# Whole two-layer network in hand-synchronised engine streams: weight ring with hi/lo float32r split, SwiGLU blocks, relative-bias attention, stick-breaking attention, layer norms

A Trainium2 kernel in raw Bass, reviewed for correctness before it was run.

## The reference

~~~python
import math
import jax, jax.numpy as jnp
from jax import lax
import numpy as np
D_MODEL = 1024
BATCH = 1
SEQ = 256
DEPTH = 2
CHUNK = 64
N_MIXERS = 2
N_HEADS_A = 16
HEAD_DIM_A = D_MODEL // N_HEADS_A
LEFT_CHUNKS = 8
BAND = (LEFT_CHUNKS + 1) * CHUNK
REL_CLIP = 128
N_HEADS_B = 16
HEAD_DIM_B = D_MODEL // N_HEADS_B
SB_BLOCK = 128
D_FF = 2816
ALPHA = (2.0 * DEPTH) ** 0.25
BETA = (8.0 * DEPTH) ** -0.25
LN_EPS = 1e-5
N_A_LAYERS = (DEPTH + N_MIXERS - 1) // N_MIXERS
N_B_LAYERS = DEPTH // N_MIXERS
kernel_name = "hybrid_chunked_relbias_stickbreaking_macaron_deepnorm"
def layer_norm(x, g, b):
    xf = x.astype(jnp.float32)
    mu = jnp.mean(xf, axis=-1, keepdims=True)
    var = jnp.mean(jnp.square(xf - mu), axis=-1, keepdims=True)
    y = (xf - mu) * lax.rsqrt(var + LN_EPS)
    return (y * g.astype(jnp.float32) + b.astype(jnp.float32)).astype(x.dtype)
def swiglu(x, w_gate, w_up, w_down):
    return (jax.nn.silu(x @ w_gate) * (x @ w_up)) @ w_down
def rel_bias_band(rel_table):
    i = np.arange(CHUNK)[:, None]
    j = np.arange(BAND)[None, :]
    rel = (np.clip(i - j + LEFT_CHUNKS * CHUNK, -REL_CLIP, REL_CLIP) + REL_CLIP).astype(np.int32)
    return jnp.transpose(rel_table[rel], (2, 0, 1))
def chunked_rel_attention(x, w_qkv, w_o, rel_table):
    B, S, _ = x.shape
    n_chunks = S // CHUNK
    qkv = (x @ w_qkv).reshape(B, S, 3, N_HEADS_A, HEAD_DIM_A)
    q, k, v = qkv[:, :, 0], qkv[:, :, 1], qkv[:, :, 2]
    pad = LEFT_CHUNKS * CHUNK
    k_pad = jnp.pad(k, ((0, 0), (pad, 0), (0, 0), (0, 0)))
    v_pad = jnp.pad(v, ((0, 0), (pad, 0), (0, 0), (0, 0)))
    bias = rel_bias_band(rel_table).astype(jnp.float32)
    key_offset = jnp.arange(BAND) - pad
    scale = HEAD_DIM_A ** -0.5
    def one_chunk(c):
        start = c * CHUNK
        q_c = lax.dynamic_slice_in_dim(q, start, CHUNK, axis=1)
        k_c = lax.dynamic_slice_in_dim(k_pad, start, BAND, axis=1)
        v_c = lax.dynamic_slice_in_dim(v_pad, start, BAND, axis=1)
        s = jnp.einsum('bqhd,bkhd->bhqk', q_c, k_c,
                       preferred_element_type=jnp.float32) * scale + bias
        valid = (start + key_offset) >= 0
        s = jnp.where(valid[None, None, None, :], s, -jnp.inf)
        p = jax.nn.softmax(s, axis=-1).astype(v_c.dtype)
        return jnp.einsum('bhqk,bkhd->bqhd', p, v_c)
    out = lax.map(one_chunk, jnp.arange(n_chunks))
    out = jnp.transpose(out, (1, 0, 2, 3, 4)).reshape(B, S, D_MODEL)
    return out @ w_o
def stick_breaking_attention(x, w_qkv, w_o):
    B, S, _ = x.shape
    qkv = (x @ w_qkv).reshape(B, S, 3, N_HEADS_B, HEAD_DIM_B)
    q, k, v = qkv[:, :, 0], qkv[:, :, 1], qkv[:, :, 2]
    scale = HEAD_DIM_B ** -0.5
    outs = []
    for blk in range(S // SB_BLOCK):
        q0 = blk * SB_BLOCK
        kv_len = q0 + SB_BLOCK
        q_b = q[:, q0:kv_len]
        k_b = k[:, :kv_len]
        v_b = v[:, :kv_len]
        z = jnp.einsum('bqhd,bkhd->bhqk', q_b, k_b,
                       preferred_element_type=jnp.float32) * scale
        t_pos = q0 + jnp.arange(SB_BLOCK)[:, None]
        s_pos = jnp.arange(kv_len)[None, :]
        causal = s_pos < t_pos
        log_beta = jnp.where(causal, jax.nn.log_sigmoid(z), -jnp.inf)
        log_1m_beta = jnp.where(causal, jax.nn.log_sigmoid(-z), 0.0)
        stick = lax.cumsum(log_1m_beta, axis=log_1m_beta.ndim - 1, reverse=True) - log_1m_beta
        a = jnp.exp(log_beta + stick).astype(v_b.dtype)
        outs.append(jnp.einsum('bhqk,bkhd->bqhd', a, v_b))
    out = jnp.concatenate(outs, axis=1).reshape(B, S, D_MODEL)
    return out @ w_o
def setup_inputs(seed: int = 0) -> dict:
    key = jax.random.key(seed)
    ks = jax.random.split(key, 16)
    d_sc = D_MODEL ** -0.5
    f_sc = D_FF ** -0.5
    x = jax.random.normal(ks[0], (BATCH, SEQ, D_MODEL), jnp.float32)
    def qkv_weights(k, n):
        kq, kk, kv = jax.random.split(k, 3)
        wq = jax.random.normal(kq, (n, D_MODEL, D_MODEL), jnp.float32) * d_sc
        wk = jax.random.normal(kk, (n, D_MODEL, D_MODEL), jnp.float32) * d_sc
        wv = jax.random.normal(kv, (n, D_MODEL, D_MODEL), jnp.float32) * (d_sc * BETA)
        return jnp.concatenate([wq, wk, wv], axis=-1)
    w_qkv_a = qkv_weights(ks[1], N_A_LAYERS)
    w_o_a = jax.random.normal(ks[2], (N_A_LAYERS, D_MODEL, D_MODEL), jnp.float32) * (d_sc * BETA)
    rel_bias = jax.random.normal(ks[3], (2 * REL_CLIP + 1, N_HEADS_A), jnp.float32) * 0.5
    w_qkv_b = qkv_weights(ks[4], N_B_LAYERS)
    w_o_b = jax.random.normal(ks[5], (N_B_LAYERS, D_MODEL, D_MODEL), jnp.float32) * (d_sc * BETA)
    ffn_w_gate = jax.random.normal(ks[6], (DEPTH, 2, D_MODEL, D_FF), jnp.float32) * d_sc
    ffn_w_up = jax.random.normal(ks[7], (DEPTH, 2, D_MODEL, D_FF), jnp.float32) * d_sc
    ffn_w_down = jax.random.normal(ks[8], (DEPTH, 2, D_FF, D_MODEL), jnp.float32) * (f_sc * BETA)
    ln_g = 1.0 + 0.02 * jax.random.normal(ks[9], (DEPTH, 3, D_MODEL), jnp.float32)
    ln_b = 0.02 * jax.random.normal(ks[10], (DEPTH, 3, D_MODEL), jnp.float32)
    return {"x": x, "w_qkv_a": w_qkv_a, "w_o_a": w_o_a, "rel_bias": rel_bias,
            "w_qkv_b": w_qkv_b, "w_o_b": w_o_b, "ffn_w_gate": ffn_w_gate,
            "ffn_w_up": ffn_w_up, "ffn_w_down": ffn_w_down, "ln_g": ln_g, "ln_b": ln_b}
def reference(x, w_qkv_a, w_o_a, rel_bias, w_qkv_b, w_o_b, ffn_w_gate, ffn_w_up,
              ffn_w_down, ln_g, ln_b):
    for i in range(DEPTH):
        h = swiglu(x, ffn_w_gate[i, 0], ffn_w_up[i, 0], ffn_w_down[i, 0])
        x = layer_norm(ALPHA * x + 0.5 * h, ln_g[i, 0], ln_b[i, 0])
        j = i // N_MIXERS
        if i % N_MIXERS == 0:
            y = chunked_rel_attention(x, w_qkv_a[j], w_o_a[j], rel_bias)
        else:
            y = stick_breaking_attention(x, w_qkv_b[j], w_o_b[j])
        x = layer_norm(ALPHA * x + y, ln_g[i, 1], ln_b[i, 1])
        h = swiglu(x, ffn_w_gate[i, 1], ffn_w_up[i, 1], ffn_w_down[i, 1])
        x = layer_norm(ALPHA * x + 0.5 * h, ln_g[i, 2], ln_b[i, 2])
    return x
_drawn_inputs = setup_inputs
def setup_inputs(seed=0):
    import zlib
    import numpy as np
    out = dict(_drawn_inputs(seed))
    spreads = {}
    factors = {'rel_bias': 4.443}
    for name, (base, spread) in spreads.items():
        noise = np.random.default_rng([zlib.crc32(name.encode()), seed]).standard_normal(out[name].shape)
        drawn = base * np.exp(spread * noise) if base else spread * noise
        out[name] = __import__('jax').numpy.asarray(drawn.astype(out[name].dtype))
    for name, factor in factors.items():
        out[name] = (out[name] * factor).astype(out[name].dtype)
    return out
~~~

## The kernel

A first version; none has passed the check yet.

The kernel runs both layers in one launch with explicit semaphores. Weights stream through a four-slot ring; each unit is split into a float32r high part (ScalarE) and low part (VectorE), and three products recover near-fp32 matmuls. Attention works on head pairs while the next group's projections fill the PE. Relative bias is read from a table indexed by distance, and stick-breaking uses a reversed multiplicative scan. Layer norm is split over VectorE and GpSimd, with the 0.5 on the FFN branch folded into `2 * ALPHA` and `4 * EPS`.

~~~python
from contextlib import ExitStack
import concourse.bass as bass
from concourse import mybir
F32 = mybir.dt.float32
F32R = mybir.dt.float32r
ALU = mybir.AluOpType
ACT = mybir.ActivationFunctionType
AX_X = mybir.AxisListType.X
P = 128
SEQ, D, FF, HEADS, HD = 256, 1024, 2816, 16, 64
DEPTH = 2
ROWS = SEQ // P
KD = D // P
KF = FF // P
HALF = D // 2
CHUNK_F = 256
CHUNKS = FF // CHUNK_F
CLIP = 128
ATT_CHUNK = 64
GROUP = 4
GROUPS = HEADS // GROUP
PAIRS = HEADS // 2
SCALE = HD ** -0.5
ALPHA = (2.0 * DEPTH) ** 0.25
EPS = 1e-5
MASKED = -1e30
HELD = 3
RING = 4
UNITS_FFN = 2 * CHUNKS + KF // 2
UNITS_MIX = 4 * GROUPS
FFN_UNIT = [0, UNITS_FFN + UNITS_MIX, 2 * UNITS_FFN + UNITS_MIX, 3 * UNITS_FFN + 2 * UNITS_MIX]
MIX_UNIT = [UNITS_FFN, 3 * UNITS_FFN + UNITS_MIX]
UNITS = 4 * UNITS_FFN + 2 * UNITS_MIX
FFN_NORM = [0, 2, 3, 5]
MIX_NORM = [1, 4]
NORMS = 3 * DEPTH
NORM_UNIT = [MIX_UNIT[0], FFN_UNIT[1], FFN_UNIT[2], MIX_UNIT[1], FFN_UNIT[3], UNITS]
NORM_SCALE = [(2 * ALPHA, 4 * EPS), (ALPHA, EPS), (2 * ALPHA, 4 * EPS)] * DEPTH
KEYS = 384
SPANS = [(256, 384), (0, 256)]
DIAG = 128
def build(nc, x_in, w_qkv, w_o, rel_bias, w_gate, w_up, w_down, ln_g, ln_b, table, out):
    with ExitStack() as ctx:
        def sb(name, shape, dt=F32):
            return ctx.enter_context(nc.sbuf_tensor(name, shape, dt))
        def sem(name):
            return ctx.enter_context(nc.semaphore(name))
        raw = [sb(f"raw{s}", [P, 2048]) for s in range(RING)]
        w_hi = [sb(f"w_hi{s}", [P, 2048], F32R) for s in range(RING)]
        w_lo = [sb(f"w_lo{s}", [P, 2048], F32R) for s in range(RING)]
        x = sb("x", [P, ROWS, D])
        xT_hi = sb("xT_hi", [P, KD, SEQ], F32R)
        xT_lo = sb("xT_lo", [P, KD, SEQ], F32R)
        hT_hi = sb("hT_hi", [P, KF, SEQ], F32R)
        hT_lo = sb("hT_lo", [P, KF, SEQ], F32R)
        gate_act = sb("gate_act", [P, ROWS, CHUNK_F])
        hidden = sb("hidden", [P, ROWS, CHUNK_F])
        gain = sb("gain", [P, D])
        shift = sb("shift", [P, D])
        qT = [sb(f"qT{g}", [P, 2, SEQ]) for g in range(2)]
        kT = [sb(f"kT{g}", [P, 2, SEQ]) for g in range(2)]
        v = [sb(f"v{g}", [P, ROWS, GROUP * HD]) for g in range(2)]
        probs = [sb(f"probs{p}", [P, 2, KEYS]) for p in range(2)]
        stick = sb("stick", [P, 2, KEYS])
        probsT = sb("probsT", [P, 2, KEYS])
        rel = [sb(f"rel{p}", [P, 2, 2 * P]) for p in range(2)]
        ident = sb("ident", [P, P])
        restart = sb("restart", [P, KEYS])
        stats = sb("stats", [P, 2, 6])
        mean_var = sb("mean_var", [P, 2])
        var_eps = sb("var_eps", [P, 1])
        rstd = sb("rstd", [P, 1])
        power = sb("power", [P, 1])
        top = sb("top", [P, 2, 4])
        neg_top = sb("neg_top", [P, 2, 4])
        total = sb("total", [P, 2, 4])
        inv_total = sb("inv_total", [P, 2, 4])
        ones = probs[0][0:1, 1, 0:P]
        tab = probs[1][:, 0, 0:3 * HEADS].rearrange("p (t h) -> p t h", t=3)
        tab_row = probsT[0:HEADS, 0, 0:3 * P]
        psum = ctx.enter_context(nc.psum_tensor("psum", [P, 8, 512], F32))
        GU = [[psum[:, 0, :], psum[:, 1, :]], [psum[:, 2, :], psum[:, 3, :]]]
        TURN = psum[:, 4, :]
        Y = [[psum[:, 5, :], psum[:, 6, :]], [psum[:, 7, :], psum[:, 3, :]]]
        XT = [psum[:, 4, :], psum[:, 1, :]]
        SCORES = psum[:, 0:2, 0:KEYS]
        PROJ = psum[:, 2:4, 0:SEQ]
        HEADOUT = psum[:, 4, 0:SEQ]
        raw_loaded = [sem(f"raw_loaded{s}") for s in range(RING)]
        hi_done, lo_done, unit_used = sem("hi_done"), sem("lo_done"), sem("unit_used")
        x_loaded = sem("x_loaded")
        norm_loaded = sem("norm_loaded")
        xT_psum, xT_hi_done, xT_lo_done = sem("xT_psum"), sem("xT_hi_done"), sem("xT_lo_done")
        gu_done = sem("gu_done")
        silu_done, hidden_done = sem("silu_done"), sem("hidden_done")
        hT_psum, hT_hi_done, hT_lo_done = sem("hT_psum"), sem("hT_hi_done"), sem("hT_lo_done")
        y_done = sem("y_done")
        resid_done = sem("resid_done")
        stats_done, mean_done, eps_done = sem("stats_done"), sem("mean_done"), sem("eps_done")
        rstd_done, centred_done, gained_done, x_ready = (sem("rstd_done"), sem("centred_done"),
                                                         sem("gained_done"), sem("x_ready"))
        proj_done = sem("proj_done")
        proj_copied = sem("proj_copied")
        scores_done = sem("scores_done")
        biased_done, neg_top_done, exp_done, inv_done = (sem("biased_done"), sem("neg_top_done"),
                                                         sem("exp_done"), sem("inv_done"))
        sigmoid_done, masked_done, stick_done = sem("sigmoid_done"), sem("masked_done"), sem("stick_done")
        probs_ready, probsT_psum, probsT_done = sem("probs_ready"), sem("probsT_psum"), sem("probsT_done")
        headout_done, headout_hi, headout_lo = sem("headout_done"), sem("headout_hi"), sem("headout_lo")
        rel_loaded = [sem(f"rel_loaded{p}") for p in range(2)]
        tab_loaded, tab_psum, tab_copied, tab_stored = (sem("tab_loaded"), sem("tab_psum"),
                                                        sem("tab_copied"), sem("tab_stored"))
        const_set, const_ready = sem("const_set"), sem("const_ready")
        stored = sem("stored")
        block = ctx.enter_context(nc.Block())
        def as_gu(t):
            return t[:].rearrange("p (k n) -> p k n", k=KD // 2)
        def as_qkv(t):
            return t[:].rearrange("p (k n) -> p k n", k=KD)
        def as_rows(t):
            return t[:].rearrange("p (k n) -> p k n", k=2)
        def mixer_unit(u):
            return ("vqk"[u % 3], u // 3) if u < 3 * GROUPS else ("o", u - 3 * GROUPS)
        @block.sync
        def _(sp):
            def slot_free(n):
                sp.wait_ge(lo_done, n - RING + 1)
            def load_gate_up(f, c, n, slot, wait):
                for kh in range(2):
                    s = (slot + kh) % RING
                    if wait:
                        slot_free(n + kh)
                    dst = as_gu(raw[s])
                    for w, at in ((w_gate, 0), (w_up, CHUNK_F)):
                        src = w[f // 2, f % 2, kh * HALF:(kh + 1) * HALF, bass.ds(c * CHUNK_F, CHUNK_F)]
                        sp.dma_start(dst[:, :, at:at + CHUNK_F],
                                     src.rearrange("(k p) n -> p k n", p=P)).then_inc(raw_loaded[s], 16)
            def load_rows(w, k0, n):
                s = n % RING
                slot_free(n)
                for kk in range(2):
                    sp.dma_start(as_rows(raw[s])[:, kk, :],
                                 w[(k0 + kk) * P:(k0 + kk + 1) * P, :]).then_inc(raw_loaded[s], 16)
            def load_ffn(f):
                n0 = FFN_UNIT[f]
                for c in range(2):
                    load_gate_up(f, c, n0 + 2 * c, n0 + 2 * c, wait=n0 + 2 * c >= RING)
                with sp.Fori(1, CHUNKS // 2) as i:
                    for cc in range(2):
                        load_gate_up(f, i * 2 + cc, i * 4 + (n0 + 2 * cc), n0 + 2 * cc, wait=True)
                c = CHUNKS - 1
                load_gate_up(f, c, n0 + 2 * c, n0 + 2 * c, wait=True)
                for d in range(KF // 2):
                    load_rows(w_down[f // 2, f % 2], 2 * d, n0 + 2 * CHUNKS + d)
            def load_mixer(m):
                for u in range(UNITS_MIX):
                    n = MIX_UNIT[m] + u
                    what, g = mixer_unit(u)
                    if what == "o":
                        load_rows(w_o[m], 2 * g, n)
                        continue
                    s = n % RING
                    slot_free(n)
                    at = "qkv".index(what) * D + g * GROUP * HD
                    for kh in range(2):
                        src = w_qkv[m][kh * HALF:(kh + 1) * HALF, at:at + GROUP * HD]
                        sp.dma_start(as_qkv(raw[s])[:, kh * 4:kh * 4 + 4, :],
                                     src.rearrange("(k p) n -> p k n", p=P)).then_inc(raw_loaded[s], 16)
            for r in range(ROWS):
                sp.dma_start(x[:, r, :], x_in[0, r * P:(r + 1) * P, :]).then_inc(x_loaded, 16)
            for m in range(DEPTH):
                load_ffn(2 * m)
                load_mixer(m)
                load_ffn(2 * m + 1)
            for r in range(ROWS):
                sp.wait_ge(x_ready, (NORMS - 1) * ROWS + r + 1)
                sp.dma_start(out[0, r * P:(r + 1) * P, :], x[:, r, :]).then_inc(stored, 16)
            sp.wait_ge(stored, 16 * ROWS)
        @block.tensor
        def _(pe):
            def unit_ready(n):
                pe.wait_ge(lo_done, n + 1)
            def transpose_x(t, r):
                if t == 0:
                    pe.wait_ge(x_loaded, 16 * ROWS)
                else:
                    pe.wait_ge(x_ready, (t - 1) * ROWS + r + 1)
                for hb in range(2):
                    if r > 0:
                        pe.wait_ge(xT_lo_done, 4 * t + hb + 1)
                    for k in range(4):
                        kk = 4 * hb + k
                        last = pe.transpose(XT[hb][:, k * P:(k + 1) * P], x[:, r, kk * P:(kk + 1) * P], ident[:])
                    last.then_inc(xT_psum, 1)
            def xT_ready(t, r):
                pe.wait_ge(xT_lo_done, 4 * t + 2 * r + 2)
            def three(acc, st, mv, first, last):
                pe.matmul(acc, st[0], mv[0], start=first, stop=False)
                pe.matmul(acc, st[1], mv[0], start=False, stop=False)
                return pe.matmul(acc, st[0], mv[1], start=False, stop=last)
            def gate_up(r, par, slot, n, release):
                for kh in range(2):
                    s = (slot + kh) % RING
                    if not release:
                        unit_ready(n + kh)
                    for k in range(4):
                        kk = 4 * kh + k
                        rows = slice(r * P, (r + 1) * P)
                        last = three(GU[par][r], (xT_hi[:, kk, rows], xT_lo[:, kk, rows]),
                                     (as_gu(w_hi[s])[:, k, :], as_gu(w_lo[s])[:, k, :]), kk == 0, kk == KD - 1)
                    if release and kh == 0:
                        last.then_inc(unit_used, 1)
                return last
            def turn_hidden(h_wait, t_wait):
                pe.wait_ge(hidden_done, h_wait)
                if t_wait is not None:
                    pe.wait_ge(hT_lo_done, t_wait)
                for j in range(2):
                    for r in range(ROWS):
                        last = pe.transpose(TURN[:, (2 * j + r) * P:(2 * j + r + 1) * P],
                                            hidden[:, r, j * P:(j + 1) * P], ident[:])
                last.then_inc(hT_psum, 1)
            def ffn_matmul(f, t):
                n0 = FFN_UNIT[f]
                xT_ready(t, 0)
                def other_rows():
                    transpose_x(t, 1)
                    xT_ready(t, 1)
                gate_up(0, 0, n0, n0, False).then_inc(gu_done, 1)
                other_rows()
                gate_up(1, 0, n0, n0, True).then_inc(unit_used, 1)
                with pe.Fori(0, CHUNKS // 2) as i:
                    for cc in (1, 2):
                        chunk_in_loop(f, i, cc)
                n0 = FFN_UNIT[f] + 2 * CHUNKS
                for d in range(KF // 2 - HELD):
                    unit_ready(n0 + d)
                    if d == 0:
                        pe.wait_ge(hidden_done, (f * CHUNKS + CHUNKS - 1) * ROWS)
                    if d == 1:
                        turn_hidden((f + 1) * CHUNKS * ROWS, (f + 1) * CHUNKS - 1)
                    pe.wait_ge(hT_lo_done, f * CHUNKS + d + 1)
                    for r in range(ROWS):
                        last = rows_block(r, d, n0 + d, KF // 2)
                    last.then_inc(unit_used, 1)
                for r in range(ROWS):
                    for d in range(KF // 2 - HELD, KF // 2):
                        unit_ready(n0 + d)
                        pe.wait_ge(hT_lo_done, f * CHUNKS + d + 1)
                        last = rows_block(r, d, n0 + d, KF // 2)
                        if r == 1:
                            last.then_inc(unit_used, 1)
                    if r == 0:
                        last.then_inc(y_done, 1)
            def chunk_in_loop(f, i, cc):
                n0, h0, t0 = FFN_UNIT[f], f * CHUNKS * ROWS, f * CHUNKS
                n, par, slot = i * 4 + (n0 + 2 * cc), cc % 2, n0 + 2 * cc
                if h0 + 2 * cc - 3 > 0:
                    pe.wait_ge(hidden_done, i * 4 + (h0 + 2 * cc - 3))
                gate_up(0, par, slot, n, False).then_inc(gu_done, 1)
                if t0 + cc - 1 > 0:
                    turn_hidden(i * 4 + (h0 + 2 * cc), i * 2 + (t0 + cc - 1))
                else:
                    turn_hidden(i * 4 + (h0 + 2 * cc), i * 2)
                pe.wait_ge(hidden_done, i * 4 + (h0 + 2 * cc - 2)) if h0 + 2 * cc - 2 > 0 else None
                gate_up(1, par, slot, n, True).then_inc(unit_used, 1)
            def rows_block(r, d, n, count):
                s = n % RING
                rows = slice(r * P, (r + 1) * P)
                for kk in range(2):
                    k = 2 * d + kk
                    for half in range(2):
                        cols = slice(half * HALF, (half + 1) * HALF)
                        last = three(Y[r][half], (hT_hi[:, k, rows], hT_lo[:, k, rows]),
                                     (as_rows(w_hi[s])[:, kk, cols], as_rows(w_lo[s])[:, kk, cols]),
                                     k == 0, k == 2 * count - 1)
                return last
            def proj_block(m, t, g, b):
                idx = m * 6 * GROUPS + 6 * g + b
                n = MIX_UNIT[m] + 3 * g + b // 2
                s = n % RING
                hi, lo = as_qkv(w_hi[s]), as_qkv(w_lo[s])
                if b % 2 == 0:
                    unit_ready(n)
                if 6 * g + b >= 2:
                    pe.wait_ge(proj_copied, idx - 1)
                acc = PROJ[:, b % 2, :]
                for k in range(KD):
                    if b < 2:
                        rows = slice(b * P, (b + 1) * P)
                        last = three(acc, (xT_hi[:, k, rows], xT_lo[:, k, rows]), (hi[:, k, :], lo[:, k, :]),
                                     k == 0, k == KD - 1)
                    else:
                        cols = slice(b % 2 * P, (b % 2 + 1) * P)
                        last = three(acc, (hi[:, k, cols], lo[:, k, cols]), (xT_hi[:, k, :], xT_lo[:, k, :]),
                                     k == 0, k == KD - 1)
                last.then_inc(proj_done if b % 2 == 0 else unit_used, 1)
            def out_block(m, g, r):
                n = MIX_UNIT[m] + 3 * GROUPS + g
                unit_ready(n)
                pe.wait_ge(headout_lo, m * PAIRS + 2 * g + 2)
                last = rows_block(r, g, n, GROUPS)
                if r == 1:
                    last.then_inc(unit_used, 1)
                elif g == GROUPS - 1:
                    last.then_inc(y_done, 1)
            def scores(m, pp):
                g, p = pp // 2, pp % 2
                pe.wait_ge(proj_copied, m * 6 * GROUPS + 6 * g + 6)
                if m * PAIRS + pp > 0:
                    pe.wait_ge(probsT_done, m * PAIRS + pp)
                q, k = qT[g % 2], kT[g % 2]
                for h in range(2):
                    part = slice(h * HD, (h + 1) * HD)
                    for r, (a, b) in enumerate(SPANS):
                        last = pe.matmul(SCORES[:, h, a:b], q[part, p, r * P:(r + 1) * P], k[part, p, 0:b - a],
                                         start=True, stop=True)
                last.then_inc(scores_done, 1)
            def turn_probs(m, pp):
                pe.wait_ge(probs_ready, m * PAIRS + pp + 1)
                pr = probs[pp % 2]
                for h in range(2):
                    for to, at in ((0, 2 * P), (P, 0), (2 * P, P)):
                        last = pe.transpose(SCORES[:, h, to:to + P], pr[:, h, at:at + P], ident[:])
                last.then_inc(probsT_psum, 1)
            def head_out(m, pp):
                g, p = pp // 2, pp % 2
                pe.wait_ge(probsT_done, m * PAIRS + pp + 1)
                if m * PAIRS + pp > 0:
                    pe.wait_ge(headout_lo, m * PAIRS + pp)
                for h in range(2):
                    acc = HEADOUT[h * HD:(h + 1) * HD, :]
                    cols = slice((2 * p + h) * HD, (2 * p + h + 1) * HD)
                    pe.matmul(acc, v[g % 2][:, 0, cols], probsT[:, h, 0:2 * P], start=True, stop=False)
                    last = pe.matmul(acc[:, P:2 * P], v[g % 2][:, 1, cols], probsT[:, h, 2 * P:3 * P],
                                     start=False, stop=True)
                last.then_inc(headout_done, 1)
            def mixer_matmul(m, t):
                def work(g, b):
                    if g < GROUPS:
                        proj_block(m, t, g, b)
                    elif b < 5:
                        out_block(m, b // 2, b % 2)
                xT_ready(t, 0)
                proj_block(m, t, 0, 0)
                transpose_x(t, 1)
                xT_ready(t, 1)
                proj_block(m, t, 0, 1)
                for b in range(2, 6):
                    work(0, b)
                for g in range(GROUPS):
                    for p in range(2):
                        scores(m, 2 * g + p)
                        work(g + 1, 3 * p)
                        work(g + 1, 3 * p + 1)
                        turn_probs(m, 2 * g + p)
                        work(g + 1, 3 * p + 2)
                        head_out(m, 2 * g + p)
                out_block(m, GROUPS - 1, 0)
                out_block(m, GROUPS - 2, 1)
                out_block(m, GROUPS - 1, 1)
            pe.wait_ge(const_ready, 2)
            pe.wait_ge(tab_loaded, 48)
            pe.matmul(Y[0][0][0:HEADS, 0:P], tab[:, 0, :], ident[:], start=True, stop=True)
            pe.matmul(Y[0][0][0:HEADS, P:2 * P], tab[:, 1, :], ident[:], start=True, stop=True)
            pe.matmul(Y[0][0][0:HEADS, 2 * P:3 * P], tab[0:1, 2, :], ones, start=True, stop=True).then_inc(tab_psum, 1)
            transpose_x(0, 0)
            for m in range(DEPTH):
                ffn_matmul(2 * m, 3 * m)
                transpose_x(3 * m + 1, 0)
                mixer_matmul(m, 3 * m + 1)
                transpose_x(3 * m + 2, 0)
                ffn_matmul(2 * m + 1, 3 * m + 2)
                if m < DEPTH - 1:
                    transpose_x(3 * m + 3, 0)
        @block.scalar
        def _(act):
            def hi_part(n, s, count):
                act.wait_ge(raw_loaded[s], count * 32)
                act.wait_ge(unit_used, n - RING + 1)
                act.activation(w_hi[s][:], raw[s][:], ACT.Copy).then_inc(hi_done, 1)
            def hi_unit(n):
                if n >= UNITS:
                    return
                if n < RING:
                    act.wait_ge(raw_loaded[n], 32)
                    act.activation(w_hi[n][:], raw[n][:], ACT.Copy).then_inc(hi_done, 1)
                else:
                    hi_part(n, n % RING, n // RING + 1)
            def silu(f, c, r, par):
                idx = c * 2 + (f * CHUNKS * ROWS + r)
                if r == 0:
                    act.wait_ge(gu_done, c + (f * CHUNKS + 1))
                else:
                    act.wait_ge(unit_used, c * 2 + (FFN_UNIT[f] + 2))
                if not (isinstance(c, int) and c == 0):
                    act.wait_ge(hidden_done, idx - 1)
                act.activation(gate_act[:, r, :], GU[par][r][:, 0:CHUNK_F], ACT.Silu).then_inc(silu_done, 1)
            def hT_hi_part(f, c):
                act.wait_ge(hT_psum, c + (f * CHUNKS + 1))
                act.activation(hT_hi[:, bass.ds(c * 2, 2), :], TURN.rearrange("p (k n) -> p k n", k=2),
                               ACT.Copy).then_inc(hT_hi_done, 1)
            def xT_hi_part(t, r):
                for hb in range(2):
                    act.wait_ge(xT_psum, 4 * t + 2 * r + hb + 1)
                    act.activation(xT_hi[:, 4 * hb:4 * hb + 4, r * P:(r + 1) * P],
                                   XT[hb].rearrange("p (k n) -> p k n", k=4), ACT.Copy).then_inc(xT_hi_done, 1)
            def ffn_scalar(f, t):
                n0 = FFN_UNIT[f]
                xT_hi_part(t, 1)
                hi_unit(n0 + 2)
                hi_unit(n0 + 3)
                silu(f, 0, 0, 0)
                with act.Fori(0, CHUNKS // 2) as i:
                    for cc in (1, 2):
                        c = i * 2 + cc
                        silu(f, c - 1, 1, (cc - 1) % 2)
                        for kh in range(2):
                            nn = n0 + 2 * cc + 2 + kh
                            hi_part(i * 4 + nn, nn % RING, i + (nn // RING + 1))
                        silu(f, c, 0, cc % 2)
                        hT_hi_part(f, c - 1)
                silu(f, CHUNKS - 1, 1, 0)
                n0 += 2 * CHUNKS
                hi_unit(n0 + 2)
                hT_hi_part(f, CHUNKS - 1)
                for d in range(3, KF // 2 + 2):
                    hi_unit(n0 + d)
            def copy_proj(m, g, b):
                if g >= GROUPS:
                    return
                if b % 2 == 0:
                    act.wait_ge(proj_done, m * 3 * GROUPS + 3 * g + b // 2 + 1)
                else:
                    act.wait_ge(unit_used, MIX_UNIT[m] + 3 * g + b // 2 + 1)
                if g >= 2:
                    act.wait_ge(headout_done, m * PAIRS + 2 * (g - 1))
                src = PROJ[:, b % 2, :]
                if b < 2:
                    act.activation(v[g % 2][:, b, :], src, ACT.Copy).then_inc(proj_copied, 1)
                elif b < 4:
                    act.activation(qT[g % 2][:, b - 2, :], src, ACT.Copy, scale=SCALE).then_inc(proj_copied, 1)
                else:
                    act.activation(kT[g % 2][:, b - 4, :], src, ACT.Copy).then_inc(proj_copied, 1)
            def exps(m, pp):
                par = pp % 2
                act.wait_ge(neg_top_done, m * PAIRS + pp + 1)
                for h in range(2):
                    for r, (a, b) in enumerate(SPANS):
                        j = 2 * h + r
                        act.activation(probs[par][:, h, a:b], probs[par][:, h, a:b], ACT.Exp,
                                       bias=neg_top[:, par, j:j + 1],
                                       accum_out=total[:, par, j:j + 1]).then_inc(exp_done, 1)
            def sigmoids(m, pp):
                act.wait_ge(scores_done, m * PAIRS + pp + 1)
                if pp >= 2:
                    act.wait_ge(probsT_psum, m * PAIRS + pp - 1)
                act.activation(probs[pp % 2][:], SCORES, ACT.Sigmoid).then_inc(sigmoid_done, 1)
                if pp >= 1:
                    act.wait_ge(probs_ready, m * PAIRS + pp)
                act.activation(stick[:], SCORES, ACT.Sigmoid, scale=-1.0).then_inc(sigmoid_done, 1)
            def probsT_copy(m, pp):
                act.wait_ge(probsT_psum, m * PAIRS + pp + 1)
                if m * PAIRS + pp > 0:
                    act.wait_ge(headout_done, m * PAIRS + pp)
                act.activation(probsT[:], SCORES, ACT.Copy).then_inc(probsT_done, 1)
            def headout_hi_part(m, pp):
                act.wait_ge(headout_done, m * PAIRS + pp + 1)
                act.activation(hT_hi[:, pp, :], HEADOUT, ACT.Copy).then_inc(headout_hi, 1)
            def mixer_scalar(m, t):
                n0 = MIX_UNIT[m]
                weights = exps if m % 2 == 0 else sigmoids
                hi_unit(n0 + 2)
                copy_proj(m, 0, 0)
                xT_hi_part(t, 1)
                copy_proj(m, 0, 1)
                hi_unit(n0 + 3)
                copy_proj(m, 0, 2)
                copy_proj(m, 0, 3)
                hi_unit(n0 + 4)
                copy_proj(m, 0, 4)
                copy_proj(m, 0, 5)
                for g in range(GROUPS):
                    n = n0 + 3 * (g + 1)
                    hi_unit(n + 2)
                    weights(m, 2 * g)
                    copy_proj(m, g + 1, 0)
                    copy_proj(m, g + 1, 1)
                    probsT_copy(m, 2 * g)
                    hi_unit(n + 3)
                    copy_proj(m, g + 1, 2)
                    headout_hi_part(m, 2 * g)
                    weights(m, 2 * g + 1)
                    copy_proj(m, g + 1, 3)
                    hi_unit(n + 4)
                    copy_proj(m, g + 1, 4)
                    probsT_copy(m, 2 * g + 1)
                    copy_proj(m, g + 1, 5)
                    headout_hi_part(m, 2 * g + 1)
            act.wait_ge(tab_psum, 1)
            act.activation(tab_row, Y[0][0][0:HEADS, 0:3 * P], ACT.Copy).then_inc(tab_copied, 1)
            hi_unit(0)
            xT_hi_part(0, 0)
            hi_unit(1)
            for m in range(DEPTH):
                ffn_scalar(2 * m, 3 * m)
                xT_hi_part(3 * m + 1, 0)
                mixer_scalar(m, 3 * m + 1)
                hi_unit(MIX_UNIT[m] + UNITS_MIX + 1)
                xT_hi_part(3 * m + 2, 0)
                ffn_scalar(2 * m + 1, 3 * m + 2)
                if m < DEPTH - 1:
                    xT_hi_part(3 * m + 3, 0)
        @block.vector
        def _(dve):
            def lo_part(n, s):
                dve.wait_ge(hi_done, n + 1)
                dve.tensor_tensor(w_lo[s][:], raw[s][:], w_hi[s][:], ALU.subtract).then_inc(lo_done, 1)
            def lo_unit(n):
                if n < UNITS:
                    lo_part(n, n % RING)
            def hidden_rows(f, c, r, par, first=False):
                idx = c * 2 + (f * CHUNKS * ROWS + r)
                dve.wait_ge(silu_done, idx + 1)
                if not first:
                    dve.wait_ge(hT_psum, c + f * CHUNKS)
                dve.tensor_tensor(hidden[:, r, :], GU[par][r][:, CHUNK_F:], gate_act[:, r, :],
                                  ALU.mult).then_inc(hidden_done, 1)
            def hT_lo_part(f, c):
                dve.wait_ge(hT_hi_done, c + (f * CHUNKS + 1))
                dve.tensor_tensor(hT_lo[:, bass.ds(c * 2, 2), :], TURN.rearrange("p (k n) -> p k n", k=2),
                                  hT_hi[:, bass.ds(c * 2, 2), :], ALU.subtract).then_inc(hT_lo_done, 1)
            def xT_lo_part(t, r):
                for hb in range(2):
                    dve.wait_ge(xT_hi_done, 4 * t + 2 * r + hb + 1)
                    dst = (slice(None), slice(4 * hb, 4 * hb + 4), slice(r * P, (r + 1) * P))
                    dve.tensor_tensor(xT_lo[dst], XT[hb].rearrange("p (k n) -> p k n", k=4), xT_hi[dst],
                                      ALU.subtract).then_inc(xT_lo_done, 1)
            def norm(l, r):
                scale, eps = NORM_SCALE[l]
                at = ROWS * l + r
                if r == 0:
                    dve.wait_ge(y_done, l + 1)
                else:
                    dve.wait_ge(unit_used, NORM_UNIT[l])
                for half in range(2):
                    cols = slice(half * HALF, (half + 1) * HALF)
                    dve.scalar_tensor_tensor(x[:, r, cols], x[:, r, cols], scale, Y[r][half],
                                             ALU.mult, ALU.add).then_inc(resid_done, 1)
                for half in range(2):
                    dve.wait_ge(resid_done, 2 * at + half + 1)
                    dve.bn_stats(stats[:, half, :], x[:, r, half * HALF:(half + 1) * HALF]).then_inc(stats_done, 1)
                dve.wait_ge(stats_done, 2 * at + 2)
                if at > 0:
                    dve.wait_ge(centred_done, at)
                dve.bn_aggr(mean_var[:], stats[:].rearrange("p a b -> p (a b)")).then_inc(mean_done, 1)
                dve.wait_ge(mean_done, at + 1)
                dve.tensor_scalar(var_eps[:], mean_var[:, 1:2], eps, None, ALU.add).then_inc(eps_done, 1)
                dve.wait_ge(rstd_done, at + 1)
                dve.tensor_scalar(x[:, r, :], x[:, r, :], mean_var[:, 0:1], rstd[:, 0:1],
                                  ALU.subtract, ALU.mult).then_inc(centred_done, 1)
                dve.wait_ge(centred_done, at + 1)
                dve.wait_ge(norm_loaded, 32 * (l + 1))
                dve.tensor_tensor(x[:, r, :], x[:, r, :], gain[:], ALU.mult).then_inc(gained_done, 1)
            def ffn_vector(f, t):
                n0 = FFN_UNIT[f]
                if t > 0:
                    norm(t - 1, 1)
                xT_lo_part(t, 1)
                lo_unit(n0 + 2)
                hidden_rows(f, 0, 0, 0, first=True)
                lo_unit(n0 + 3)
                with dve.Fori(0, CHUNKS // 2) as i:
                    for cc in (1, 2):
                        c = i * 2 + cc
                        hidden_rows(f, c - 1, 1, (cc - 1) % 2, first=True)
                        nn = n0 + 2 * cc + 2
                        lo_part(i * 4 + nn, nn % RING)
                        hidden_rows(f, c, 0, cc % 2)
                        lo_part(i * 4 + (nn + 1), (nn + 1) % RING)
                        hT_lo_part(f, c - 1)
                hidden_rows(f, CHUNKS - 1, 1, 0)
                n0 += 2 * CHUNKS
                lo_unit(n0 + 2)
                hT_lo_part(f, CHUNKS - 1)
                for d in range(3, KF // 2 + 1):
                    lo_unit(n0 + d)
                norm(FFN_NORM[f], 0)
                lo_unit(n0 + KF // 2 + 1)
            def soften(m, pp):
                par = pp % 2
                dve.wait_ge(scores_done, m * PAIRS + pp + 1)
                dve.wait_ge(rel_loaded[par], 32 * (pp // 2 + 1))
                if pp >= 2:
                    dve.wait_ge(probsT_psum, pp - 1)
                    dve.wait_ge(exp_done, 4 * (pp - 1))
                for h in range(2):
                    for r, (a, b) in enumerate(SPANS):
                        j = 2 * h + r
                        dve.tensor_tensor_reduce(probs[par][:, h, a:b], SCORES[:, h, a:b],
                                                 rel[par][:, h, 0:b - a][:, ::-1], 1.0, -3.0e38, ALU.add, ALU.max,
                                                 top[:, par, j:j + 1]).then_inc(biased_done, 1)
                dve.wait_ge(biased_done, 4 * (pp + 1))
                dve.tensor_scalar(neg_top[:, par, :], top[:, par, :], -1.0, None, ALU.mult).then_inc(neg_top_done, 1)
            def normalise(m, pp):
                par = pp % 2
                dve.wait_ge(exp_done, 4 * (pp + 1))
                dve.reciprocal(inv_total[:, par, :], total[:, par, :]).then_inc(inv_done, 1)
                dve.wait_ge(inv_done, pp + 1)
                for h in range(2):
                    for r, (a, b) in enumerate(SPANS):
                        j = 2 * h + r
                        last = dve.tensor_scalar(probs[par][:, h, a:b], probs[par][:, h, a:b],
                                                 inv_total[:, par, j:j + 1], None, ALU.mult)
                last.then_inc(probs_ready, 1)
            def sticks(m, pp):
                dve.wait_ge(masked_done, 2 * pp + 2)
                for h in range(2):
                    dve.tensor_tensor_scan(stick[:, h, ::-1], stick[:, h, ::-1], restart[:, ::-1], 1.0,
                                           ALU.mult, ALU.max).then_inc(stick_done, 1)
            def break_sticks(m, pp):
                dve.wait_ge(stick_done, 2 * pp + 2)
                dve.tensor_tensor(probs[pp % 2][:, :, 0:KEYS - 1], probs[pp % 2][:, :, 0:KEYS - 1],
                                  stick[:, :, 1:KEYS], ALU.mult).then_inc(probs_ready, 1)
            def headout_lo_part(m, pp):
                dve.wait_ge(headout_hi, m * PAIRS + pp + 1)
                dve.tensor_tensor(hT_lo[:, pp, :], HEADOUT, hT_hi[:, pp, :],
                                  ALU.subtract).then_inc(headout_lo, 1)
            def mixer_vector(m, t):
                n0 = MIX_UNIT[m]
                first, second = (soften, normalise) if m % 2 == 0 else (sticks, break_sticks)
                lo_unit(n0 + 2)
                norm(t - 1, 1)
                xT_lo_part(t, 1)
                lo_unit(n0 + 3)
                lo_unit(n0 + 4)
                for g in range(GROUPS):
                    n = n0 + 3 * (g + 1)
                    first(m, 2 * g)
                    lo_unit(n + 2)
                    second(m, 2 * g)
                    lo_unit(n + 3)
                    headout_lo_part(m, 2 * g)
                    first(m, 2 * g + 1)
                    second(m, 2 * g + 1)
                    lo_unit(n + 4)
                    headout_lo_part(m, 2 * g + 1)
                norm(t, 0)
                lo_unit(n0 + UNITS_MIX + 1)
            lo_unit(0)
            xT_lo_part(0, 0)
            lo_unit(1)
            for m in range(DEPTH):
                ffn_vector(2 * m, 3 * m)
                xT_lo_part(3 * m + 1, 0)
                mixer_vector(m, 3 * m + 1)
                xT_lo_part(3 * m + 2, 0)
                ffn_vector(2 * m + 1, 3 * m + 2)
                if m < DEPTH - 1:
                    xT_lo_part(3 * m + 3, 0)
            norm(NORMS - 1, 1)
        @block.gpsimd
        def _(pool):
            def load_norm(l):
                for dst, src in ((gain, ln_g), (shift, ln_b)):
                    row = src[l // 3, l % 3:l % 3 + 1, :]
                    pool.dma_start(dst[:], row.to_broadcast([P, D])).then_inc(norm_loaded, 16)
            def norm(l, r):
                at = ROWS * l + r
                pool.wait_ge(eps_done, at + 1)
                if at > 0:
                    pool.wait_ge(centred_done, at)
                pool.tensor_tensor(rstd[:], var_eps[:], power[:], ALU.pow).then_inc(rstd_done, 1)
                pool.wait_ge(gained_done, at + 1)
                pool.tensor_tensor(x[:, r, :], x[:, r, :], shift[:], ALU.add).then_inc(x_ready, 1)
            def load_rel(pp):
                for row, col in ((0, ATT_CHUNK), (ATT_CHUNK, 0)):
                    src = bass.AP(tensor=table.tensor, offset=2 * pp * 3 * P + 1 + row + col,
                                  ap=[[1, ATT_CHUNK], [3 * P, 2], [1, 2 * P - col]])
                    pool.dma_start(rel[pp % 2][row:row + ATT_CHUNK, :, col:], src).then_inc(rel_loaded[pp % 2], 16)
            pool.memset(ident[:], 0.0).then_inc(const_set, 1)
            pool.memset(ones, 1.0).then_inc(const_ready, 1)
            pool.dma_start(tab[:, 0:2, :], rel_bias[0:2 * P, :].rearrange("(t p) h -> p t h", p=P)).then_inc(tab_loaded, 32)
            pool.dma_start(tab[0:1, 2, :], rel_bias[2 * P:2 * P + 1, :]).then_inc(tab_loaded, 16)
            pool.wait_ge(const_set, 1)
            pool.affine_select(ident[:], ident[:], pattern=[[-1, P]], compare_op=ALU.not_equal, fill=1.0,
                               base=0, channel_multiplier=1).then_inc(const_ready, 1)
            pool.memset(power[:], -0.5).then_inc(const_ready, 1)
            pool.memset(restart[:], 0.0).then_inc(const_set, 1)
            pool.wait_ge(const_set, 2)
            for a, b in SPANS:
                pool.memset(restart[:, b - 1:b], 1.0).then_inc(const_set, 1)
            for p in range(2):
                pool.memset(rel[p][0:ATT_CHUNK, :, 0:ATT_CHUNK], MASKED).then_inc(const_set, 1)
            pool.wait_ge(const_set, 6)
            load_norm(0)
            pool.wait_ge(tab_copied, 1)
            pool.dma_start(table, tab_row).then_inc(tab_stored, 16)
            pool.wait_ge(tab_stored, 16)
            load_rel(0)
            load_rel(1)
            for l in range(NORMS):
                for r in range(ROWS):
                    norm(l, r)
                if l + 1 < NORMS:
                    pool.wait_ge(x_ready, ROWS * l + 2)
                    load_norm(l + 1)
                if l == 0:
                    for pp in range(2, PAIRS):
                        pool.wait_ge(biased_done, 4 * (pp - 1))
                        load_rel(pp)
                if l == 3:
                    for pp in range(PAIRS):
                        for k, (t, fill) in enumerate(((probs[pp % 2], 0.0), (stick, 1.0))):
                            pool.wait_ge(sigmoid_done, 2 * pp + k + 1)
                            d = t[:, :, DIAG:].rearrange("p h (b n) -> p h b n", b=2)
                            pool.affine_select(d, d, pattern=[[0, 2], [0, 2], [-1, P]], compare_op=ALU.is_gt,
                                               fill=fill, base=0, channel_multiplier=1).then_inc(masked_done, 1)
def kernel(x, w_qkv_a, w_o_a, rel_bias, w_qkv_b, w_o_b, ffn_w_gate, ffn_w_up, ffn_w_down, ln_g, ln_b):
    import numpy as np
    import concourse.bacc as bacc
    from concourse.bass_utils import run_bass_kernel_spmd
    nc = bacc.Bacc("TRN2", target_bir_lowering=False, num_devices=1)
    given = dict(x=x, w_qkv_a=w_qkv_a, w_o_a=w_o_a, rel_bias=rel_bias, w_qkv_b=w_qkv_b, w_o_b=w_o_b,
                 ffn_w_gate=ffn_w_gate, ffn_w_up=ffn_w_up, ffn_w_down=ffn_w_down, ln_g=ln_g, ln_b=ln_b)
    arrays = {"in_" + name: np.ascontiguousarray(a) for name, a in given.items()}
    t = {name[3:]: nc.dram_tensor(name, a.shape, F32, kind="ExternalInput").ap() for name, a in arrays.items()}
    table = nc.dram_tensor("bias_by_distance", (HEADS, 3 * P), F32, kind="Internal").ap()
    out = nc.dram_tensor("out", (1, SEQ, D), F32, kind="ExternalOutput").ap()
    build(nc, t["x"], (t["w_qkv_a"][0], t["w_qkv_b"][0]), (t["w_o_a"][0], t["w_o_b"][0]), t["rel_bias"],
          t["ffn_w_gate"], t["ffn_w_up"], t["ffn_w_down"], t["ln_g"], t["ln_b"], table, out)
    return run_bass_kernel_spmd(nc, [arrays], core_ids=[0]).results[0]["out"]
~~~

## The check

The check is the build for the chip, then a run in the instruction-level simulator with its race detector on. The run must end, and the outputs must be finite and agree with the reference within bounds. The ways it can end:

A. it passes
B. a data race: two accesses to the same memory (SBUF, PSUM or DRAM) that nothing orders, a PSUM bank conflict among them
C. a semaphore race: a wait that different increments can meet, or an increment or clear that is not ordered with a wait and can change what the wait sees
D. deadlock or hang: instructions wait on each other for ever, whether the build finds the cycle, the simulator stops, or the run times out
E. NaN or inf turns up in an output or on the way
F. wrong values: finite, but they differ from the reference by more than the check allows
G. a read of memory that was never written or still holds another tile's data, or an access out of bounds
H. the build refuses the kernel: no space, an operand or instruction that the hardware rules do not allow, or a check of the builder such as low-precision accumulation
I. the chip stops the program with an error

## The review, before the run

**Weight ring.** Units number 33, 16, 33, 33, 16, 33, or 164 in all, and `FFN_UNIT` = [0, 49, 82, 131] and `MIX_UNIT` = [33, 115] agree.
- Every unit is exactly two DMAs, so `count * 32` needs both.
- The next load into a slot waits `lo_done` ≥ n-3.
- `hi_part` waits `unit_used` ≥ n-3, and `lo_part` follows through `hi_done`.
- hi and lo run in unit order across stages: 22, 23 in the loop, 24, 25–34 in the tail, then 35, 36, 37 in the mixer, up to 49 and 50.
- With `HELD = 3`, down unit d=10 needs only d=6 released, so there is no cycle.

**FFN loop.** For f=0, cc=1 the guard `if h0 + 2 * cc - 3 > 0` drops the wait on every trip, not only the first.
- At trip i≥1 the bank needs `hidden_done` ≥ 4i-1. The previous chunk's `turn_hidden` already waited for 4i, so it is closed.
- The second guard drops a need of 4i, but `turn_hidden` in the same chunk waits for 4i+2.
- `hidden` is single-buffered. Row 0 waits `hT_psum` ≥ c, and row 1 inherits that wait.
- `gate_act` is held by `hidden_done` ≥ idx-1.

**PSUM banks.**
- Bank 3 is GU[1][1], PROJ[1] and Y[1][1]. Down d=0 waits 20 hidden increments, which covers chunk 9. The first out block follows `scores`, which waited for all 24 projection copies. The next stage touches bank 3 only after `transpose_x(t, 1)` saw the row-1 norm.
- In banks 1 and 4, XT, TURN, SCORES and HEADOUT are released through `xT_lo_done`, `hT_lo_done`, `probsT_done` and `headout_lo`, and `GU[0][1]` through `hidden_done`.
- Several `start=True` matmuls share a bank in `scores`. The Trainium skill's page "PSUM — Partial Sum Buffer" says only bits are cleared, not data, and none of these accumulates.
- The two heads of HEADOUT lie in different quadrants, and the second matmul adds onto set bits.

**Mixer order.** Tracing g=0..3 on PE, ScalarE and VectorE finds every wait met by earlier work. `copy_proj` for g≥2 waits 2(g-1) head outputs, which frees the q/k/v pair. For m=1, `stick` is reused after `probs_ready` ≥ 8+pp.

**Bias and mask.** `rel[p, h, C]` = table[1+p+C]; reversed, it gives table[p+W-j] = q-k+128 for both spans. The largest index is 383, and the last read element is 6143 of 6144. The masked corner `rel[0:64, :, 0:64]` is exactly the unseen chunk.

**Stick scan.** Columns 255 and 383 are always masked to 1, so `max` with `restart` resets the product correctly. `probs` there is 0, so the shift by one crosses no span.

**Norms.** `mean_var`, `var_eps`, `rstd`, `gain` and `shift` each have a wait before reuse. `NORM_UNIT` matches the end of each stage. Pool's bias reloads and masks sit between norms in the order VectorE needs.

**Overlays.** `ones`, `tab` and `tab_row` live in `probs` and `probsT`. The chain tab_stored → rel_loaded → probs_ready → probsT_psum orders their reuse.

**Same-engine order.** `power` has no direct wait. Pool later waits `const_set` ≥ 2 on the memset after it, which suffices if an engine completes in order. `normalise` relies on the same.

**Space.** Large tensors take 210,944 bytes per partition and small ones about 200. The Trainium skill's page "SBUF — State Buffer" gives about 208 KiB (212,992), so it fits with under 2 KiB spare.

**Least trust.** The builder surface comes first: `.then_inc(tab_loaded, 32)` on one DMA, reversed slices such as `stick[:, h, ::-1]`, `to_broadcast` on a DRAM row, and the tight SBUF. The Trainium skill's page "DMA: Bandwidth & Descriptors" describes completion increments that are larger multiples of 16, and the wait for 48 needs both loads, so this looks legal. After that come float32r rounding and the activation tables, where the three-product split leaves margin.

A 0.62, B 0.08, C 0.04, D 0.03, E 0.02, F 0.07, G 0.02, H 0.11, I 0.01

Forecast: A.

## The result

The version passed the check.

## Why

The run shows one pass; no earlier try and no run with a part left out is shown. What follows is a count from the code, and each slip named is not run.

**Weight ring.** A unit is two loads of 16, and `act.wait_ge(raw_loaded[s], count * 32)` needs both. A slot's raw buffer is reloaded only after `sp.wait_ge(lo_done, n - RING + 1)`. Its split copies are rewritten only after `act.wait_ge(unit_used, n - RING + 1)`. ScalarE and VectorE take the 164 units in the same rising order, so both counters name the unit they mean.

**Held down-projection units.** With `HELD = 3`, the row-0 pass holds d = 8, 9 and 10. The high part of d = 10 needs d = 6 released, and that happens in the earlier loop. `HELD = 5` would hold d = 6 until the row-1 pass, which PE reaches only after using d = 10 for row 0. The tensor and scalar streams would then wait for each other.

**Guards in the rolled loop.** For f = 0 and cc = 1, `if h0 + 2 * cc - 3 > 0` is false in every trip, so the bank wait is never emitted. Trip i needs `hidden_done` ≥ 4i-1. For i ≥ 1, `turn_hidden` in trip i-1 with cc = 2 already waited for 4(i-1)+4 = 4i. The second dropped wait needs 4i, and the `turn_hidden` just before it waits for 4i+2. Moving that call after `gate_up(1, ...)` would remove this second cover, though the wait for 4i in the previous trip would still stand.

**PSUM bank 3.** It serves as `GU[1][1]`, `PROJ[:, 1]` and `Y[1][1]`. Down unit d = 0 waits for `(f * CHUNKS + CHUNKS - 1) * ROWS` hidden parts, so chunk 9 has left the bank. In the next stage, `transpose_x(t, 1)` waits for the row-1 norm's `x_ready` before PE writes the bank again. The last trip's `turn_hidden` (i = 4, cc = 2), earlier in the same PE stream, already waited for this same count, so the d = 0 wait is a second cover.

**Constants.** `const_ready` gets three increments, while PE has `pe.wait_ge(const_ready, 2)`. In Pool order these are `ones`, the identity's `affine_select`, then `power`, so the second means the identity is ready. If the `power` memset stood before `affine_select`, 2 could be reached with the identity unfinished.

**Borrowed storage.** `ones`, `tab` and `tab_row` lie in `probs` and `probsT`. `pool.wait_ge(tab_stored, 16)` precedes `load_rel`. `soften` waits on `rel_loaded` before its first write of `probs`, and `probsT_copy` comes later still.

**Bias.** `rel` holds table entry 1+p+C. Reversal gives C = W-1-j, so the index is p+W-j, which is q-k+128 for W = 128 and for W = 256. The corner set to `MASKED` is skipped by the load that starts at column 64.

**Stick scan.** The strict comparison leaves columns 255 and 383 masked in every row: `stick` is 1 and `probs` is 0 there. `restart` is 1 in both, so `max` resets the product. Without the 1 in column 255, row 0's product would run into row 1's.

**Space.** The tensors add up to 211,140 bytes per partition against about 212,992 usable, and the build accepted them.

The evidence does not say how far the outputs lie from the bounds, nor how much of that the float32r split contributes.

## On a chip

The Trainium skill's page "ScalarE: Activation LUTs" says that `Silu`, `Sigmoid` and `Exp` come from tables that are not fp32-exact. The use of `power` without a wait of its own looks safe: the page "GPSIMD Engine Reference" warns about partitions another core wrote, and here each core reads its own. How float32r rounds on the chip, and so the margin of the three products, rests on nothing shown.

## The review in hindsight

The forecast was right. A useful step was working the dropped guards out with numbers: the need of 4i-1 was set against the 4i that the previous chunk's `turn_hidden` had already waited for. Together with unit numbers followed across stage boundaries and the bank-3 handovers, this closed the places where a race or a deadlock was likeliest.

One gap is worth naming. Under same-engine order it named `power` and `normalise`, but not `pe.wait_ge(const_ready, 2)`, which faces three increments. That wait also rests on the Pool engine signalling in program order, and the order of the three instructions shows it to be sound.

The remark that the three-product split "leaves margin" was stated without a number, and the pass does not supply one.

## What to carry to other kernels

When a wait inside a rolled loop is guarded by a build-time condition, check every trip for which it is left out, and find the other wait that covers the same count. When one PSUM bank has several roles, list them in time order and name the wait at each handover. For a ring whose units are held across two passes, compare the oldest held unit with the release that the newest one needs. When a semaphore gets more increments than a wait asks for, find what fixes which ones come first: here it is one compute engine's program order, while the issue order of DMAs does not fix the order in which they complete.
